# Position of the adaLN chunk products inside the tensor engine's attention work loop

A Trainium2 kernel in raw Bass, reviewed for correctness before it was run.

## The reference

~~~python
import jax, jax.numpy as jnp
from jax import lax
import numpy as np
D_MODEL = 1024
BATCH = 1
SEQ = 128
DEPTH = 4
DEC_BATCH = 1
DEC_SEQ = 512
PAST_LEN = 128
GRID_W = 64
N_MIXERS = 3
N_HEADS = 16
N_KV_HEADS = 4
HEAD_DIM = D_MODEL // N_HEADS
Q_PER_KV = N_HEADS // N_KV_HEADS
QKV_DIM = (N_HEADS + 2 * N_KV_HEADS) * HEAD_DIM
WINDOW = 128
BLOCK = 128
ROPE_THETA = 10000.0
POOL_WINDOWS = (2, 4, 8, 16)
N_POOL_GROUPS = 4
POOL_GROUP_DIM = D_MODEL // N_POOL_GROUPS
N_FFT_GROUPS = 4
FFT_GROUP_DIM = D_MODEL // N_FFT_GROUPS
D_FF = ((8 * D_MODEL // 3 + 127) // 128) * 128
CONV_W = 3
EPS = 1e-6
NEG_INF = -1e30
N_ATTN_LAYERS = (DEPTH + 2) // 3
N_POOL_LAYERS = (DEPTH + 1) // 3
N_FFT_LAYERS = DEPTH // 3
kernel_name = 'hybrid_diffusion_prefix_trunk_step'
def rmsnorm(x, g):
    xf = x.astype(jnp.float32)
    y = xf * lax.rsqrt(jnp.mean(xf * xf, axis=-1, keepdims=True) + EPS)
    return (y * g.astype(jnp.float32)).astype(x.dtype)
def ada_mods(cond, w, b):
    cond = cond.reshape(-1, D_MODEL)
    mod = (jax.nn.silu(cond) @ w + b)[:, None, :]
    return jnp.split(mod, 6, axis=-1)
def modulate(h, shift, scale):
    return h * (1 + scale) + shift
def axial_rope(x):
    L = x.shape[1]
    rows_n = L // GRID_W
    rows = jnp.repeat(jnp.arange(rows_n), GRID_W)
    cols = jnp.tile(jnp.arange(GRID_W), rows_n)
    half = HEAD_DIM // 2
    inv_freq = 1.0 / (ROPE_THETA ** (jnp.arange(0, half, 2, dtype=jnp.float32) / half))
    def rot(xp, pos):
        ang = pos.astype(jnp.float32)[:, None] * inv_freq
        cos = jnp.cos(ang)[None, :, None, :]
        sin = jnp.sin(ang)[None, :, None, :]
        x1, x2 = jnp.split(xp.astype(jnp.float32), 2, axis=-1)
        return jnp.concatenate([x1 * cos - x2 * sin, x1 * sin + x2 * cos], axis=-1)
    return jnp.concatenate([rot(x[..., :half], rows), rot(x[..., half:], cols)], axis=-1).astype(x.dtype)
def qkv_proj(h, w_qkv, q_norm, k_norm):
    B, L, _ = h.shape
    q, k, v = jnp.split(h @ w_qkv, [N_HEADS * HEAD_DIM, (N_HEADS + N_KV_HEADS) * HEAD_DIM], axis=-1)
    q = rmsnorm(q.reshape(B, L, N_HEADS, HEAD_DIM), q_norm)
    k = rmsnorm(k.reshape(B, L, N_KV_HEADS, HEAD_DIM), k_norm)
    v = v.reshape(B, L, N_KV_HEADS, HEAD_DIM)
    return q, k, v
def attend_block(qb, keys, values, masks, sink):
    scale = HEAD_DIM ** -0.5
    scores = []
    for kp, mk in zip(keys, masks):
        s = jnp.einsum('bqkgd,bskd->bkgqs', qb, kp).astype(jnp.float32) * scale
        if mk is not None:
            s = jnp.where(mk, s, NEG_INF)
        scores.append(s)
    sink_f = sink.astype(jnp.float32).reshape(1, N_KV_HEADS, Q_PER_KV, 1)
    m = sink_f
    for s in scores:
        m = jnp.maximum(m, jnp.max(s, axis=-1))
    denom = jnp.exp(sink_f - m)
    out = jnp.zeros(qb.shape, jnp.float32)
    for s, vp in zip(scores, values):
        p = jnp.exp(s - m[..., None])
        denom = denom + jnp.sum(p, axis=-1)
        out = out + jnp.einsum('bkgqs,bskd->bqkgd', p.astype(vp.dtype), vp).astype(jnp.float32)
    out = out / jnp.moveaxis(denom, -1, 1)[..., None]
    return out.astype(qb.dtype)
def context_attention(q, k, v, sink):
    B, S = q.shape[:2]
    nqb = S // BLOCK
    qg = jnp.moveaxis(q.reshape(B, nqb, BLOCK, N_KV_HEADS, Q_PER_KV, HEAD_DIM), 1, 0)
    out = lax.map(lambda qb: attend_block(qb, [k], [v], [None], sink), qg)
    return jnp.moveaxis(out, 0, 1).reshape(B, S, N_HEADS * HEAD_DIM)
def latent_attention(q, k, v, ctx_k, ctx_v, sink):
    B, L = q.shape[:2]
    nqb = L // BLOCK
    qg = jnp.moveaxis(q.reshape(B, nqb, BLOCK, N_KV_HEADS, Q_PER_KV, HEAD_DIM), 1, 0)
    pad = ((0, 0), (BLOCK, BLOCK), (0, 0), (0, 0))
    k_pad = jnp.pad(k, pad)
    v_pad = jnp.pad(v, pad)
    qi = jnp.arange(BLOCK)
    sj = jnp.arange(3 * BLOCK)
    band = jnp.abs((sj[None, :] - BLOCK) - qi[:, None]) <= WINDOW
    def one_block(args):
        n, qb = args
        kw = lax.dynamic_slice_in_dim(k_pad, n * BLOCK, 3 * BLOCK, axis=1)
        vw = lax.dynamic_slice_in_dim(v_pad, n * BLOCK, 3 * BLOCK, axis=1)
        kpos = n * BLOCK - BLOCK + sj
        mask = band & ((kpos >= 0) & (kpos < L))[None, :]
        return attend_block(qb, [kw, ctx_k], [vw, ctx_v], [mask, None], sink)
    out = lax.map(one_block, (jnp.arange(nqb), qg))
    return jnp.moveaxis(out, 0, 1).reshape(B, L, N_HEADS * HEAD_DIM)
def pool_mix(h, w, scale):
    B, L, D = h.shape
    hf = h.astype(jnp.float32)
    cs = jnp.concatenate([jnp.zeros((B, 1, D), jnp.float32), jnp.cumsum(hf, axis=1)], axis=1)
    t = jnp.arange(L)
    outs = []
    for g, win in enumerate(POOL_WINDOWS):
        lo = win // 2
        hi = win - lo - 1
        start = jnp.clip(t - lo, 0, L)
        end = jnp.clip(t + hi + 1, 0, L)
        csg = cs[..., g * POOL_GROUP_DIM:(g + 1) * POOL_GROUP_DIM]
        mean = (csg[:, end] - csg[:, start]) / (end - start).astype(jnp.float32)[None, :, None]
        outs.append(mean - hf[..., g * POOL_GROUP_DIM:(g + 1) * POOL_GROUP_DIM])
    pooled = jnp.stack(outs, axis=2).astype(h.dtype)
    mixed = jnp.einsum('blgc,gcd->blgd', pooled, w).reshape(B, L, D)
    return mixed * scale
def fourier_mix(h, w):
    B, L, D = h.shape
    hg = h.astype(jnp.float32).reshape(B, L, N_FFT_GROUPS, FFT_GROUP_DIM)
    f = jnp.fft.fft2(hg, axes=(1, 3), norm='ortho').real
    return f.reshape(B, L, D).astype(h.dtype) @ w
def conv_ffn(h, w_in, conv_w, conv_b, w_out):
    u = h @ w_in
    up = jnp.pad(u, ((0, 0), (1, 1), (0, 0)))
    u = up[:, :-2] * conv_w[0] + up[:, 1:-1] * conv_w[1] + up[:, 2:] * conv_w[2] + conv_b
    gate, val = jnp.split(u, 2, axis=-1)
    return (jax.nn.silu(gate) * val) @ w_out
def trunk(x, cond, ctx_k_cache, ctx_v_cache, weights):
    (norm_mix, norm_ffn, ada_w, ada_b, attn_w_qkv, attn_q_norm, attn_k_norm, attn_sink, attn_w_o,
     pool_w, pool_scale, fnet_w, ffn_w_in, ffn_conv_w, ffn_conv_b, ffn_w_out) = weights
    is_latent = ctx_k_cache is not None
    ks, vs = [], []
    for i in range(DEPTH):
        kind, j = i % N_MIXERS, i // N_MIXERS
        sh1, sc1, g1, sh2, sc2, g2 = ada_mods(cond, ada_w[i], ada_b[i])
        h = modulate(rmsnorm(x, norm_mix[i]), sh1, sc1)
        if kind == 0:
            q, k, v = qkv_proj(h, attn_w_qkv[j], attn_q_norm[j], attn_k_norm[j])
            if is_latent:
                o = latent_attention(axial_rope(q), axial_rope(k), v,
                                     ctx_k_cache[:, j], ctx_v_cache[:, j], attn_sink[j])
            else:
                o = context_attention(q, k, v, attn_sink[j])
                ks.append(k)
                vs.append(v)
            mix = o @ attn_w_o[j]
        elif kind == 1:
            mix = pool_mix(h, pool_w[j], pool_scale[j])
        else:
            mix = fourier_mix(h, fnet_w[j])
        x = x + g1 * mix
        h = modulate(rmsnorm(x, norm_ffn[i]), sh2, sc2)
        x = x + g2 * conv_ffn(h, ffn_w_in[i], ffn_conv_w[i], ffn_conv_b[i], ffn_w_out[i])
    return x, ks, vs
def setup_inputs(seed: int = 0) -> dict:
    key = jax.random.key(seed)
    ks = jax.random.split(key, 24)
    def nrm(k, shape, scale=1.0):
        return jax.random.normal(k, shape, jnp.float32) * scale
    cache_shape = (DEC_BATCH, N_ATTN_LAYERS, PAST_LEN, N_KV_HEADS, HEAD_DIM)
    return {
        'x_prompt': nrm(ks[0], (BATCH, SEQ, D_MODEL)),
        'x_sample': nrm(ks[1], (DEC_BATCH, DEC_SEQ, D_MODEL)),
        'cache_k': nrm(ks[2], cache_shape),
        'cache_v': nrm(ks[3], cache_shape),
        'c': nrm(ks[4], (DEC_BATCH, D_MODEL)),
        'c_ctx': nrm(ks[5], (D_MODEL,)),
        'norm_mix': 1.0 + nrm(ks[6], (DEPTH, D_MODEL), 0.1),
        'norm_ffn': 1.0 + nrm(ks[7], (DEPTH, D_MODEL), 0.1),
        'ada_w': nrm(ks[8], (DEPTH, D_MODEL, 6 * D_MODEL), 0.5 * D_MODEL ** -0.5),
        'ada_b': nrm(ks[9], (DEPTH, 6 * D_MODEL), 0.02),
        'attn_w_qkv': nrm(ks[10], (N_ATTN_LAYERS, D_MODEL, QKV_DIM), D_MODEL ** -0.5),
        'attn_q_norm': 1.0 + nrm(ks[11], (N_ATTN_LAYERS, HEAD_DIM), 0.1),
        'attn_k_norm': 1.0 + nrm(ks[12], (N_ATTN_LAYERS, HEAD_DIM), 0.1),
        'attn_sink': nrm(ks[13], (N_ATTN_LAYERS, N_HEADS)),
        'attn_w_o': nrm(ks[14], (N_ATTN_LAYERS, N_HEADS * HEAD_DIM, D_MODEL), (N_HEADS * HEAD_DIM) ** -0.5),
        'pool_w': nrm(ks[15], (N_POOL_LAYERS, N_POOL_GROUPS, POOL_GROUP_DIM, POOL_GROUP_DIM), POOL_GROUP_DIM ** -0.5),
        'pool_scale': 1.0 + nrm(ks[16], (N_POOL_LAYERS, D_MODEL), 0.1),
        'fnet_w': nrm(ks[17], (N_FFT_LAYERS, D_MODEL, D_MODEL), D_MODEL ** -0.5),
        'ffn_w_in': nrm(ks[18], (DEPTH, D_MODEL, 2 * D_FF), D_MODEL ** -0.5),
        'ffn_conv_w': nrm(ks[19], (DEPTH, CONV_W, 2 * D_FF), CONV_W ** -0.5),
        'ffn_conv_b': nrm(ks[20], (DEPTH, 2 * D_FF), 0.02),
        'ffn_w_out': nrm(ks[21], (DEPTH, D_FF, D_MODEL), D_FF ** -0.5),
    }
def reference(x_prompt, x_sample, cache_k, cache_v, c, c_ctx, norm_mix, norm_ffn, ada_w, ada_b,
              attn_w_qkv, attn_q_norm, attn_k_norm, attn_sink, attn_w_o, pool_w, pool_scale, fnet_w,
              ffn_w_in, ffn_conv_w, ffn_conv_b, ffn_w_out):
    weights = (norm_mix, norm_ffn, ada_w, ada_b, attn_w_qkv, attn_q_norm, attn_k_norm, attn_sink,
               attn_w_o, pool_w, pool_scale, fnet_w, ffn_w_in, ffn_conv_w, ffn_conv_b, ffn_w_out)
    y_prompt, ctx_ks, ctx_vs = trunk(x_prompt, c_ctx, None, None, weights)
    new_cache_k = jnp.stack(ctx_ks, axis=1)
    new_cache_v = jnp.stack(ctx_vs, axis=1)
    y_sample, _, _ = trunk(x_sample, c, cache_k, cache_v, weights)
    return (y_prompt, y_sample, new_cache_k, new_cache_v)
_drawn_inputs = setup_inputs
def setup_inputs(seed=0):
    import zlib
    import numpy as np
    out = dict(_drawn_inputs(seed))
    spreads = {}
    factors = {'cache_k': 3.174, 'attn_q_norm': 8.0, 'attn_sink': 8.0, 'ffn_conv_b': 5.079}
    for name, (base, spread) in spreads.items():
        noise = np.random.default_rng([zlib.crc32(name.encode()), seed]).standard_normal(out[name].shape)
        drawn = base * np.exp(spread * noise) if base else spread * noise
        out[name] = __import__('jax').numpy.asarray(drawn.astype(out[name].dtype))
    for name, factor in factors.items():
        out[name] = (out[name] * factor).astype(out[name].dtype)
    return out
~~~

## The kernel before

This version passed the check below.

Parts that the change does not touch are left out, as marked.

~~~python
from contextlib import ExitStack
import numpy as np
import concourse.bass as bass
from concourse import mybir
F32 = mybir.dt.float32
F32R = mybir.dt.float32r
ALU = mybir.AluOpType
ACT = mybir.ActivationFunctionType
P = 128
D = 1024
KT = D // P
LAT, CTX = 512, 128
LAT0, CTX0 = 1, 514
NT = 642
TAIL = 256
MAIN = NT - TAIL
DEPTH = 4
KINDS = ("attn", "pool", "fnet", "attn")
HD = 64
NHEADS = 16
FCH = 258
FEVEN = FCH + CTX
ONE_BANKS = (7, 0, 1, 2, 3)
P_BANK, Q_BANK, E_BANK = 4, 5, 6
FF = 2816
FT = FF // P
HALF = FT // 2
AW = 256
NCH = 6 * D // AW
CT = AW // P
EPS = 1e-6
NEG = -1e30
WINDOWS = (2, 4, 8, 16)
REACH = 8
POOL_SPAN = [(max(P * b - REACH, 0), min(P * (b + 1) + REACH, LAT)) for b in range(LAT // P)]
POOL_AT = (0, P + REACH, P + REACH, 2 * P + 3 * REACH, 3 * P + 4 * REACH)
POOL_COLS = 4 * P + 4 * REACH
MIX_UNITS = {"attn": 20, "pool": 0, "fnet": 8}
FFN_UNITS = 2 * (2 * HALF + KT)
FIRST_CHUNKS = 2 * D // AW
FIRST_PAIRS = FIRST_CHUNKS // 2
FIRST_BATCHES = FIRST_PAIRS + 1
X_PARTS = ((0, 2), (2, 4), (4, 8))
FIRST_OUTPUT = {39: (0, 1, 2), 40: (3, 4), 41: (5,), 42: (6, 7)}
IDLE_TILES = {"pool": 17, "fnet": 23}
UP_ROWS = 10
DOWN_PAIRS = (8, 6)
HALF_TURNS = UP_ROWS + DOWN_PAIRS[0]
LAYER_TURNS = HALF_TURNS + UP_ROWS + DOWN_PAIRS[1]
SECOND_TILE = UP_ROWS + 2 * DOWN_PAIRS[0]
COND_COLS = 62
ROW_COLS = 32
SHIFT_AT = (0, CTX0 - 1)
SHIFTS = slice(0, CTX0, CTX0 - 1)
# ... lines 55 to 58 left out
STREAMS = ((LAT0, LAT, 0), (CTX0, CTX, 1))
# ... lines 60 to 71 left out
def build(nc, t):
    with ExitStack() as ctx:
        def sb(name, shape, dt=F32, stack=None):
            return (stack or ctx).enter_context(nc.sbuf_tensor(name, shape, dt))
        def sem(name):
            return ctx.enter_context(nc.semaphore(name))
# ... lines 78 to 168 left out
        with ExitStack() as a:
            first_w = [sb(f"first_w{c}", [P, KT, AW], F32, a) for c in range(2, FIRST_CHUNKS)]
        stage_store = sb("stage_store", [P, 64 * 256 + 64])
        assert stage_store is not None and tmp_store is not None
        ps = ctx.enter_context(nc.psum_tensor("ps", [P, 8, 512], F32))
        INV_LAT, INV_CTX = 4, 5
        SUMS = slice(256, 266)
        ADA_APART = ps[:, 6, 0:AW], ps[:, 7, 0:CT * ROW_COLS]
        ADA_SHARED = ps[:, 7, 0:AW], ps[:, 7, AW:AW + CT * ROW_COLS]
# ... lines 178 to 219 left out
        ada_in = [sem(f"ada_in{s}") for s in range(2)]
        first_in = [sem(f"first_in{c}") for c in range(2, FIRST_CHUNKS)]
        cond_in = sem("cond_in")
        wide_in = sem("wide_in")
# ... lines 224 to 287 left out
        def explicit(layer, second):
            return KINDS[layer] in ("pool", "fnet") and not second
        def z_product(s):
            return ps[:].rearrange("p b n -> p (b n)")[:, (4 + 2 * s) * 512:(4 + 2 * s) * 512 + 5 * P]
# ... lines 292 to 303 left out
        COND_CONSTS = ((cond_act, "cond"), (pick, "pick"), (ada_bias, "ada_bias"), (gains, "gains"))
        CONSTS = ((pool_scale, "pool_scale"),
                  (two_heads, "two_heads"), (ident, "ident"),
                  (head_gain, "head_gain"), (sink, "sink"))
        JOINED = ((LAT0, CTX0 - LAT0, 0), (CTX0, CTX, 1))
        N_SETUP = 7
        STAGE_IN = (5, 5, 5, 10)
        TOKEN_BLOCKS = [LAT0 + P * n for n in range(LAT // P)] + [CTX0]
        KEYS = ((128, 384), (0, 384), (0, 384), (128, 384), (128, 256))
        FIRST_KEYS = (0, 0, 1, 2, 4)
        CACHED = (384, 384, 384, 0)
        SPAN = ((128, 512), (0, 512), (0, 512), (0, 384), (128, 256))
        BLOCKS = ((1, 2, 3), (0, 1, 2, 3), (0, 1, 2, 3), (0, 1, 2), (1,))
        WORK = [(nb, tile) for nb in range(5) for tile in range(KT)]
# ... lines 318 to 323 left out
        def first_chunk(p):
            return (p + FIRST_PAIRS) % FIRST_CHUNKS
        def x_part(kk):
            return next(n for n, (_, end) in enumerate(X_PARTS) if kk < end)
        def chunk_of_work(layer, w):
            c = FIRST_CHUNKS + (w - 3 if w < 5 else w // 2 - 1)
            return c if layer == 0 and (w in (3, 4) or w % 2 == 0 and w >= 6) and c < NCH else None
        def score_bank(i):
# ... lines 332 to 338 left out
        def _(sp):
            def load_unit(u, par, k, src):
                if not isinstance(u, int) or u >= 2:
                    sp.wait_ge(lo_made, u - 1)
                sp.dma_start(w_raw[par][:, 0:k, :], src).then_inc(raw_in[par], 16)
# ... lines 344 to 347 left out
            def load_chunk(c, par, src):
                if not isinstance(c, int) or c >= 2:
                    sp.wait_ge(ada_mm, c - 1)
                sp.dma_start(ada_w[par][:], src).then_inc(ada_in[par], 16)
# ... lines 352 to 378 left out
            for dst, src in CONSTS:
                sp.dma_start(dst[:], t[src]).then_inc(const_in, 16)
            for p in range(4, FIRST_CHUNKS):
                load_first(p)
            load_units(2, 2)
            sp.dma_start(conv[:], t["conv"]).then_inc(conv_in, 16)
            sp.dma_start(cond_wide[:], t["cond_wide"]).then_inc(wide_in, 16)
            sp.wait_ge(ada_mm, FIRST_CHUNKS)
            for layer, kind in enumerate(KINDS):
                u0 = UNIT0[layer]
# ... lines 389 to 399 left out
                for n in range(MIX_UNITS[kind]):
                    if n >= (2 if layer else 4):
                        load_units(u0 + n, 1)
                    if layer == 0 and n in (2, 3):
                        load_chunk(FIRST_CHUNKS + n - 2, n % 2, chunk_rows(FIRST_CHUNKS + n - 2))
                    if kind == "attn" and n == 13:
                        sp.wait_ge(qk_ready, 10 * (a + 1))
# ... lines 407 to 409 left out
                        if layer == 0:
                            for c in range(FIRST_CHUNKS + 2, NCH):
                                load_chunk(c, c % 2, chunk_rows(c))
                if layer + 1 < DEPTH and KINDS[layer + 1] == "pool":
                    sp.wait_ge(o_done, 40 * (a + 1))
                    sp.dma_start(pool_tab[:], t["pool_tab"]).then_inc(pool_in, 16)
                for half in range(2):
# ... lines 417 to 422 left out
                    for n in range(2 * HALF):
                        load_units(ub + n, 1)
                        if kind == "pool" and not half and n == 1:
                            sp.wait_ge(row_used, turns_in(layer, 0) + 1)
                            sp.dma_start(ada_w[0][:], t["w_pool"]).then_inc(w_pool_in, 16)
# ... lines 428 to 445 left out
        def _(pool):
# ... lines 447 to 458 left out
            for layer in range(DEPTH):
                for second in (False, True):
                    m = 2 * layer + second
                    for kk in range(1, KT if m else 1):
# ... lines 463 to 469 left out
                        else:
                            pool.tensor_tensor(sq_sum[:], sq_sum[:], sq[kk % 2][:], ALU.add).then_inc(sq_added, 1)
                    if KINDS[layer] == "attn" and not second:
                        a = layer // 3
                        w0 = 40 * a
# ... lines 475 to 491 left out
        def _(pe):
# ... lines 493 to 507 left out
            def unit(u, par, k, rhs, ready=None, prior=None, middle=None, at=None, frees=False, plain=False,
                     between=None):
                pe.wait_ge(lo_made, u + 1)
                if prior is None or not isinstance(prior, int) or prior > 0:
                    pe.wait_ge(taken[par], prior)
                for kk in range(k):
                    if middle and kk == (k // 2 if at is None else at):
                        middle()
                    if between and kk in between:
# ... lines 517 to 570 left out
            def keep_warm(n, out, tile=None):
                tile = ident[:] if tile is None else tile
                for _ in range(n):
                    pe.matmul(out, tile, tile, start=True, stop=True)
            def sum_squares(layer, second):
# ... lines 576 to 580 left out
                if second and KINDS[layer] == "attn":
                    pe.wait_ge(ol_made, 40 * (layer // 3 + 1))
                if not lone:
                    block_sums(sq_sum, ones[:], 1).then_inc(sum_done, 1)
                    return
# ... lines 586 to 615 left out
            def turn_heads(layer, i):
                turn_back(RMS0[layer] + 1 + i, 2)
            def chunk_turn(c):
                return c // 2 if c < 2 else c // 2 - (FIRST_CHUNKS - 2) // 2
            def ada_multiply(batch, b, par, turn, out=ADA_APART):
                if 2 <= batch < FIRST_BATCHES:
                    weights = first_w[batch + b - 2]
                    pe.wait_ge(first_in[batch + b - 2], 16)
                else:
                    weights = ada_w[par]
                    pe.wait_ge(ada_in[par], turn * 16 + 16)
                first = isinstance(b, int) and b == 0
                if first and batch:
                    pe.wait_ge(ada_row, batch)
                    pe.wait_ge(ada_done, batch)
                for r in range(2):
                    for j in range(4):
                        mm = pe.matmul(out[0][32 * j:32 * j + 32, :],
                                       cond_act[:, 4 * r + j, bass.ds(b * 2, ROW_COLS)],
                                       weights[:, 4 * r + j, :], start=(first and r == 0), stop=(r == 1),
                                       skip_group_check=True)
                mm.then_inc(ada_mm, 1)
            def ada_turn(batch, out=ADA_APART):
                pe.wait_ge(ada_row, batch + 1)
                for n in range(CT):
                    mm = pe.matmul(out[1][:, n * ROW_COLS:(n + 1) * ROW_COLS], ada_rows[:, n * P:(n + 1) * P],
                                   pick[:], start=True, stop=True)
                mm.then_inc(ada_col, 1)
            pe.wait_ge(setup_done, N_SETUP)
            pe.wait_ge(cond_made, 1)
            pe.wait_ge(cond_in, 16 * len(COND_CONSTS))
            ada_multiply(0, 0, 0, 0)
            keep_warm(1, ps[:, INV_LAT, 0:P], ada_w[0][:, 0, 0:P])
            ada_turn(0)
            keep_warm(7, ps[:, INV_LAT, 0:P], ada_w[0][:, 0, 0:P])
            for j in range(1, FIRST_PAIRS):
                ada_multiply(j, 0, j % 2, 0)
                keep_warm(1, ps[:, INV_LAT, 0:P], ada_w[0][:, 0, 0:P])
                ada_turn(j)
                first_tiles(CT * j - 2)
                first_tiles(CT * j - 1)
            ada_multiply(FIRST_PAIRS, 0, 0, 0)
            first_tiles(KT - 2)
            ada_multiply(FIRST_PAIRS, 1, 0, 0)
            first_tiles(KT - 1)
            sum_squares(0, False)
            ada_multiply(FIRST_PAIRS, 2, 0, 0)
            ada_multiply(FIRST_PAIRS, 3, 0, 0)
            pe.wait_ge(const_in, 16 * len(CONSTS))
            keep_warm(3, ps[:, 7, 3 * P:4 * P])
            ada_turn(FIRST_PAIRS)
            turn_back(0)
            keep_warm(2, ps[:, 6, 3 * P:4 * P])
            shift_products(0)
            keep_warm(3, ps[:, 7, 3 * P:4 * P])
            shift_products(1)
            pe.wait_ge(shift_put, 1)
            for layer, kind in enumerate(KINDS):
                u0 = UNIT0[layer]
                if explicit(layer, False):
                    sum_squares(layer, False)
                    turn_back(rms_base(layer, False))
                    keep_warm(IDLE_TILES[kind], ps[:, 7, 3 * P:4 * P])
                if kind == "attn":
                    a = layer // 3
                    if layer:
                        first_units(u0, layer, False)
                    w0 = 40 * a
                    def scores(w):
                        nb, tile = WORK[w - w0]
                        ga = tile // 4
                        if w == w0:
                            pe.wait_ge(stage_in, 16 * STAGE_IN[layer])
                        if w - w0 in (0, 3):
                            wait_taken(pe, u0 + (11 if w > w0 else 10))
                        elif w == w0 + 1:
                            pe.wait_ge(q_root, 2 * (a + 1))
                        else:
                            pe.wait_ge(max_made, w - 1)
                        pe.wait_ge(qk_ready, 10 * a + tile + 3)
                        for hd in range(2):
                            rows = slice(HD * hd, HD * hd + HD)
                            q = qkv[rows, Q0 + tile, TOKEN_BLOCKS[nb]:TOKEN_BLOCKS[nb] + P]
                            out = ps[:, score_bank(w - w0) + hd, :]
                            lo, hi = KEYS[nb]
                            first = TOKEN_BLOCKS[FIRST_KEYS[nb]]
                            mm = pe.matmul(out[:, lo:hi], q, qkv[rows, K0 + ga, first:first + hi - lo],
                                           start=True, stop=True)
                            if nb < 4:
                                mm = pe.matmul(out[:, CACHED[nb]:CACHED[nb] + P], q, ck[rows, ga, :],
                                               start=True, stop=True)
                            mm.then_inc(s_done, 1)
                    def turn_values(v):
                        pe.wait_ge(qkv_out, 12 * a + V0 + v + 1)
                        if v or a:
                            pe.wait_ge(v_ready, 2 * a + v)
                        for tb in range(5):
                            at = TOKEN_BLOCKS[tb]
                            mm = pe.transpose(ps[:, 6 + tb // 4, (tb % 4) * P:(tb % 4 + 1) * P],
                                              qkv[:, V0 + v, at:at + P], ident[:])
                        mm.then_inc(v_turned, 1)
                    places = {2: {6: lambda: sum_heads(layer, 0)}, 3: {4: lambda: sum_heads(layer, 1)},
                              6: {7: lambda: sum_queries(layer, 0)}, 7: {5: lambda: turn_queries(layer, 0)},
                              10: {7: lambda: sum_queries(layer, 1)},
                              11: {1: lambda: turn_queries(layer, 1), 4: lambda: scores(w0),
                                   6: lambda: scores(w0 + 1)}}
                    for n in range(2, 12):
                        unit(u0 + n, n % 2, KT, h_tiles, None, (u0 + n) // 2, between=places.get(n))
                        if n in (2, 3):
                            turn_heads(layer, n - 2)
                    def turn(w):
                        nb, _ = WORK[w - w0]
                        for hd in range(2):
                            pe.wait_ge(p_ready, 2 * w + hd + 1)
                            if w == w0:
                                pe.wait_ge(max_made, w0 + 2)
                            if w - w0 >= 1:
                                pe.wait_ge(pt_made, 2 * (w - 1) + hd + 1)
                            for b in BLOCKS[nb]:
                                mm = pe.transpose(ps[:, 4 + hd, b * P:(b + 1) * P],
                                                  prob[(w - w0) % 3][:, hd, b * P:(b + 1) * P], ident[:])
                            mm.then_inc(t_done, 1)
                    def values(w):
                        nb, tile = WORK[w - w0]
                        ga = tile // 4
                        if w - w0 >= 2 or (w > w0 and layer == 0):
                            pe.wait_ge(ol_made, w - 1 if layer else w)
                        if w == w0:
                            pe.wait_ge(v_ready, 2 * (a + 1))
                        pe.wait_ge(pt_made, 2 * w + 2)
                        for b in BLOCKS[nb]:
                            for hd in range(2):
                                kv = slice(HD * (2 * ga + hd), HD * (2 * ga + hd + 1))
                                own = KEYS[nb][0] <= b * P < KEYS[nb][1]
                                v = v_tok[:, FIRST_KEYS[nb] + b - KEYS[nb][0] // P, kv] if own else cv[:, kv]
                                mm = pe.matmul(out_bank(layer, w)[HD * hd:HD * hd + HD, :], v,
                                               probT[(w - w0) % 3][hd][:, b * P:(b + 1) * P],
                                               start=(b == BLOCKS[nb][0]), stop=(b == BLOCKS[nb][-1]))
                        mm.then_inc(o_done, 1)
                    def first_output(kk):
                        if kk == 0:
                            pe.wait_ge(lo_made, u0 + 13)
                            pe.wait_ge(max_made, w0 + 39)
                        pe.wait_ge(ol_made, w0 + 4 * KT + kk + 1)
                        mm = products(0, kk, h_tiles(kk), kk == 0, kk == KT - 1)
                        if kk == KT - 1:
                            mm.then_inc(unit_done, 1)
                    scores(w0 + 2)
                    keep_warm(3, ps[:, 7, 3 * P:4 * P])
                    turn_values(0)
                    turn(w0)
                    scores(w0 + 3)
                    turn(w0 + 1)
                    pe.wait_ge(v_ready, 2 * a + 1)
                    keep_warm(2, ps[:, 7, 3 * P:4 * P])
                    turn_values(1)
                    for w in range(w0 + 3, w0 + 43):
                        if w + 1 < w0 + 40:
                            scores(w + 1)
                        values(w - 3)
                        if w - w0 <= 40:
                            turn(w - 1)
                        c = chunk_of_work(layer, w)
                        if c is not None:
                            ada_multiply(FIRST_BATCHES, c - FIRST_CHUNKS, c % 2, chunk_turn(c), ADA_SHARED)
                        if layer == 0 and w == 36:
                            ada_turn(FIRST_BATCHES, ADA_SHARED)
                        for kk in FIRST_OUTPUT.get(w - w0, ()):
                            first_output(kk)
                    for n in range(13, 20):
                        unit(u0 + n, n % 2, KT, h_tiles, None, (u0 + n) // 2, frees=(n == 19),
                             plain=(n == 19))
                elif kind == "pool":
                    def group_product(n):
                        par, g = n % 2, n // 2
                        pe.wait_ge(w_pool_in, 16)
                        pe.wait_ge(hh_made, KT * 2 * layer + 2 * g + 2)
                        pe.wait_ge(rstd_made, 2 * layer + 1)
                        if n >= 2:
                            pe.wait_ge(z_made, n - 1)
                        for tb in range(5):
                            at = TOKEN_BLOCKS[tb]
                            for kk in range(2):
                                mm = pe.matmul(ps[:, 4 + 2 * par + tb // 4, (tb % 4) * P:(tb % 4 + 1) * P],
                                               h_whole[:, 2 * g + kk, at:at + P], ada_w[0][:, n, kk * P:(kk + 1) * P],
                                               start=(kk == 0), stop=(kk == 1))
                        mm.then_inc(z_done, 1)
                    def pooling(n):
                        par, g = n % 2, n // 2
                        pe.wait_ge(pool_in, 16)
                        pe.wait_ge(z_made, n + 1)
                        if n < 2:
                            wait_taken(pe, u0 - 2 + n)
                        else:
                            pe.wait_ge(pool_taken, n - 1)
                        for tb in range(5):
                            t0, t1 = POOL_SPAN[tb] if tb < 4 else (0, CTX)
                            mm = pe.matmul(ps[:, 2 * par + tb // 4, t0:t1], z[par][:, tb * P:(tb + 1) * P],
                                           pool_tab[:, g, POOL_AT[tb]:POOL_AT[tb] + t1 - t0],
                                           start=(tb in (0, 4)), stop=(tb in (3, 4)), skip_group_check=True)
                        mm.then_inc(pool_done, 1)
                    for g in range(4):
                        group_product(2 * g)
                        group_product(2 * g + 1)
                        pooling(2 * g)
                        pooling(2 * g + 1)
                else:
                    def stage_one(g):
                        pe.wait_ge(hl_made, low_base(layer, False) + 2 * g + 2)
                        for tb in range(5):
                            if g and tb < 4:
                                pe.wait_ge(ab_low, 4 * (g - 1) + tb + 1)
                            elif g:
                                pe.wait_ge(ab_high, 5 * g)
                            at = TOKEN_BLOCKS[tb]
                            for kk in range(2):
                                for n, (hx, tab) in enumerate(((h_hi, tab_hi), (h_hi, tab_lo), (h_lo, tab_hi))):
                                    mm = pe.matmul(ps[:, ONE_BANKS[tb], 0:FCH], hx[:, 2 * g + kk, at:at + P],
                                                   tab[:, kk, :], start=(kk == 0 and n == 0),
                                                   stop=(kk == 1 and n == 2))
                            mm.then_inc(one_done, 1)
                    def stage_two(g):
                        s = g % 2
                        pe.wait_ge(ab_low, 4 * g + 4)
                        pe.wait_ge(ab_high, 5 * g + 5)
                        if g:
                            pe.wait_ge(even_copied, g)
                            pe.wait_ge(folded_made, 2 * g)
                            pe.wait_ge(middle_put, 2 * g)
                        for bank, col, rows, first, part in ((P_BANK, 0, P, 2, 0), (Q_BANK, P, P, 6, P),
                                                             (E_BANK, 2 * P, 1, 2, 0)):
                            pe.matmul(ps[0:rows, bank, FCH:FEVEN], ab_ctx[s][:, col:col + rows],
                                      ctx_tab[:, part:part + P], start=True, stop=True)
                            for tb in range(4):
                                for n, (ab, tab) in enumerate(((ab_hi[s], tab_hi), (ab_hi[s], tab_lo),
                                                               (ab_lo[s], tab_hi))):
                                    mm = pe.matmul(ps[0:rows, bank, 0:FCH], ab[:, tb, col:col + rows],
                                                   tab[:, first + tb, :], start=(tb == 0 and n == 0),
                                                   stop=(tb == 3 and n == 2), skip_group_check=True)
                            mm.then_inc(two_done, 1)
                    pe.wait_ge(tabl_made, 2)
                    stage_one(0)
                    stage_one(1)
                    pe.wait_ge(tabl_made, 10)
                    pe.wait_ge(ctx_tab_in, 16)
                    stage_two(0)
                    stage_one(2)
                    stage_two(1)
                    stage_one(3)
                    stage_two(2)
                    stage_two(3)
                    def folded(kk):
                        pe.wait_ge(fold_low, kk + 1)
                    for n in range(KT):
                        unit(u0 + n, n % 2, KT, h_tiles, folded if n == 0 else None, (u0 + n) // 2,
                             frees=(n == KT - 1), plain=(n == KT - 1))
                last = layer + 1 == DEPTH
                for half in range(2):
                    ub = u0 + MIX_UNITS[kind] + half * (2 * HALF + KT)
                    fl0 = (2 * layer + half) * HALF
                    if half == 0:
                        first_units(ub, layer, True)
                    else:
                        unit(ub, 0, KT, h_tiles, None, ub // 2)
                        unit(ub + 1, 1, KT, h_tiles, None, ub // 2)
                    with pe.Fori(0, HALF // 2) as i:
                        for n in range(4):
                            u = ub + 2 + n
                            unit(i * 4 + u, n % 2, KT, h_tiles, None, i * 2 + u // 2)
                    def gated(kk):
                        pe.wait_ge(fl_made, fl0 + kk + 2)
                    unit(ub + 2 * HALF, 0, HALF, f_tiles, gated, (ub + 2 * HALF) // 2)
                    unit(ub + 2 * HALF + 1, 1, HALF, f_tiles, None, (ub + 2 * HALF) // 2)
                    with pe.Fori(0, KT // 2 - 2) as i:
                        for n in range(2):
                            u = i * 2 + (ub + 2 * HALF + 2 + n)
                            unit(u, n, HALF, f_tiles, None, i + (ub + 2 * HALF + 2) // 2)
                    for n in range(KT - 2, KT):
                        u = ub + 2 * HALF + n
                        unit(u, n % 2, HALF, f_tiles, None, u // 2, plain=(half and n == KT - 1))
        @block.scalar
        def _(act):
            def split_hi(u, par, k, turn):
                if not isinstance(u, int) or u >= 2:
                    act.wait_ge(unit_done, u - 1)
                act.wait_ge(raw_in[par], turn * 16 + 16)
                act.activation(w_hi[par][:, 0:k, :], w_raw[par][:, 0:k, :], ACT.Copy).then_inc(hi_made, 1)
            def tail_copy(u, par):
                act.wait_ge(unit_done, u + 1)
                act.activation(tail[par][:], ps[:, 2 * par + 1, TAIL:2 * TAIL], ACT.Copy).then_inc(tail_copied, 1)
            def no_tail(u):
                wait_taken(act, u - 1)
                act.sem_inc(tail_copied, 1)
            def split_next(u, plain=False):
                if plain:
                    no_tail(u)
                else:
                    tail_copy(u, u % 2)
                if u + 2 < len(units):
                    split_hi(u + 2, u % 2, units[u + 2][0], (u + 2) // 2)
            def square_free(layer, second, kk):
                m = 2 * layer + second
                if kk == 0:
                    if m:
                        act.wait_ge(sum_done, m)
                elif kk >= 3:
                    act.wait_ge(sq_added, (KT - 1) * m + kk - 2)
                elif m:
                    act.wait_ge(sq_added, (KT - 1) * m)
                    if second and KINDS[layer] == "attn":
                        act.wait_ge(heads_summed, 4 * (layer // 3 + 1))
            def square(kk, src):
                dst = sq_sum if kk == 0 else sq[kk % 2]
                act.activation(dst[:], src, ACT.Square).then_inc(sq_made, 1)
            def square_tile(layer, second, kk):
                if layer == 0 and not second:
                    act.wait_ge(x_in[x_part(kk)], 16)
                elif KINDS[layer] == "pool" and second:
# ... lines 934 to 977 left out
            def norm(layer, second, first=0):
                m = 2 * layer + second
                if not explicit(layer, second):
                    gained(layer, second, range(first, KT))
                if m:
# ... lines 983 to 1013 left out
            for u in range(2):
                tail_copy(u, u)
            act.wait_ge(ada_done, FIRST_BATCHES)
            act.activation(first_shift[:, :, 0, :], mods[0][:, 0:KT, :], ACT.Copy).then_inc(shift_high, 1)
            act.wait_ge(unit_done, 2)
# ... lines 1019 to 1023 left out
            for layer, kind in enumerate(KINDS):
# ... lines 1025 to 1193 left out
                for half in range(2):
# ... lines 1195 to 1223 left out
                    else:
# ... lines 1225 to 1235 left out
                        for n in range(KT - 2, KT):
                            if not explicit(layer + 1, False):
                                gained(layer + 1, False, range(3) if n == KT - 2 else range(3, KT - 1))
                            split_next(ud + n, n == KT - 1)
                            square_tile(layer + 1, False, n)
        @block.vector
        def _(dve):
# ... lines 1243 to 1307 left out
            def gain(layer, second):
                m = 2 * layer + second
                md = mods[layer % 2]
                dve.wait_ge(ada_done, FIRST_BATCHES + 1)
                if layer:
                    dve.wait_ge(row_put, turns_in(layer, 0) + 1)
# ... lines 1314 to 1316 left out
                dve.wait_ge(gain_made, m + FIRST_PAIRS)
                if KINDS[layer] == "pool" and not second:
                    own.link(dve.tensor_tensor(pool_gate[:], md[:, 16:16 + KT, :], pool_scale[:], ALU.mult))
            def first_mods(j):
# ... lines 1321 to 1353 left out
            def norm(layer, second, first=0):
# ... lines 1355 to 1358 left out
                if first == 0:
                    gain(layer, second)
                if not explicit(layer, second):
                    gained_low(layer, second, range(first, KT))
                if m:
                    invert(r, 1)
                if KINDS[layer] == "fnet" and not second:
                    split_tables(range(4))
                dve.wait_ge(inv_turned, r + 1)
# ... lines 1368 to 1470 left out
            invert(0, 1)
            ada_copy(FIRST_PAIRS, FIRST_CHUNKS)
            ada_add(FIRST_PAIRS, 0, 0, FIRST_PAIRS)
            dve.wait_ge(ada_done, FIRST_BATCHES)
            dve.wait_ge(shift_high, 1)
            dve.tensor_tensor(first_shift[:, :, 1, :], mods[0][:, 0:KT, :], first_shift[:, :, 0, :].bitcast(F32),
# ... lines 1477 to 1481 left out
            for layer, kind in enumerate(KINDS):
# ... lines 1483 to 1491 left out
                if kind == "attn":
# ... lines 1493 to 1603 left out
                    for w in range(w0 + 3, w0 + 44):
# ... lines 1605 to 1612 left out
                        if layer == 0 and w == 35:
                            ada_copy(FIRST_BATCHES, NCH, ADA_SHARED)
                        if layer == 0 and w == 37:
                            ada_add(FIRST_BATCHES, 0, FIRST_CHUNKS, NCH - FIRST_CHUNKS, ADA_SHARED)
                    if layer == 0:
                        dve.wait_ge(ada_done, FIRST_BATCHES + 1)
                    mixed(u0 + 12, layer, gate)
                else:
# ... lines 1621 to 1697 left out
                for half in range(2):
# ... lines 1699 to 1706 left out
                    with dve.Fori(0, HALF // 2 - 1) as i:
                        own.enter(i, 4)
                        for n in range(1, 5):
                            rescale(i * 4 + (ub + n), n % 2)
                            if n % 2:
                                split_lo(i * 4 + (ub + n + 2), n % 2, KT)
                                late(n - 1, i)
                                if not last:
                                    up_dots(i * 2 + n // 2, layer, half)
                            else:
# ... lines 1717 to 1720 left out
                    for n in range(2 * HALF - 5, 2 * HALF - 1):
                        rescale(ub + n, n % 2)
                        if n % 2:
                            split_lo(ub + n + 2, n % 2, KT if n + 2 < 2 * HALF else HALF)
                            late(n - 1)
                            if not last:
                                up_dots(n // 2, layer, half)
                        else:
# ... lines 1729 to 1739 left out
                    for n in range(2):
                        update(ud + n, n, n, gate)
                        split_next(ud + n)
                        if not last:
                            down_pair(n, n, 0, layer, half)
                    with dve.Fori(0, KT // 2 - 2) as i:
                        for n in range(2):
                            update(i * 2 + (ud + 2 + n), n, i * 2 + (2 + n), gate)
                            if not last:
                                down_pair(i * 2 + (2 + n), n, i + 1, layer, half)
                            split_lo(i * 2 + (ud + 4 + n), n, HALF)
                    early = half and not last and not explicit(layer + 1, False)
                    for n in range(KT - 2, KT):
                        if early and n == KT - 2:
# ... lines 1754 to 1757 left out
                        split_next(ud + n)
                        if not last and n < DOWN_PAIRS[half]:
                            down_pair(n, n % 2, n // 2, layer, half)
def shape_constants():
# ... lines 1762 to 1804 left out
def lay_out(i):
# ... lines 1806 to 1832 left out
    q_gain = np.tile(i["attn_q_norm"], (1, 2))
    head_gain = np.stack([q_gain, np.tile(i["attn_k_norm"], (1, 2)), q_gain[:, partner]], -1)
# ... lines 1835 to 1859 left out
def kernel(**inputs):
# ... lines 1861 to 1866 left out
    t = {k[3:]: nc.dram_tensor(k, v.shape, F32, kind="ExternalInput").ap() for k, v in arrays.items()}
    for name, shape in (("y", (P, KT, NT)), ("new_k", (2, P, 2, CTX)), ("new_v", (2, P, 2, CTX))):
        t[name] = nc.dram_tensor(f"out_{name}", shape, F32, kind="ExternalOutput").ap()
# ... lines 1870 to 1876 left out
~~~

## The change

In layer 0 the remaining adaLN weight chunks are multiplied by the conditioning vector in between attention work items, so their tensor time hides in the attention loop. The change issues each chunk's `ada_multiply` right after the next item's `scores` and ahead of `values(w - 3)` and `turn(w - 1)`. Those two calls wait for softmax and copy results from other engines, so independent chunk products ahead of them should fill the tensor engine's wait. The chunk schedule, weight loads, accumulation bank and final turn stay as they were.

~~~diff
--- before.py
+++ after.py
@@ -771,14 +771,14 @@
                     turn_values(1)
                     for w in range(w0 + 3, w0 + 43):
                         if w + 1 < w0 + 40:
                             scores(w + 1)
+                        c = chunk_of_work(layer, w)
+                        if c is not None:
+                            ada_multiply(FIRST_BATCHES, c - FIRST_CHUNKS, c % 2, chunk_turn(c), ADA_SHARED)
                         values(w - 3)
                         if w - w0 <= 40:
                             turn(w - 1)
-                        c = chunk_of_work(layer, w)
-                        if c is not None:
-                            ada_multiply(FIRST_BATCHES, c - FIRST_CHUNKS, c % 2, chunk_turn(c), ADA_SHARED)
                         if layer == 0 and w == 36:
                             ada_turn(FIRST_BATCHES, ADA_SHARED)
                         for kk in FIRST_OUTPUT.get(w - w0, ()):
                             first_output(kk)
~~~

## The check

The check is the build for the chip, then a run in the instruction-level simulator with its race detector on. The run must end, and the outputs must be finite and agree with the reference within bounds. The ways it can end:

A. it passes
B. a data race: two accesses to the same memory (SBUF, PSUM or DRAM) that nothing orders, a PSUM bank conflict among them
C. a semaphore race: a wait that different increments can meet, or an increment or clear that is not ordered with a wait and can change what the wait sees
D. deadlock or hang: instructions wait on each other for ever, whether the build finds the cycle, the simulator stops, or the run times out
E. NaN or inf turns up in an output or on the way
F. wrong values: finite, but they differ from the reference by more than the check allows
G. a read of memory that was never written or still holds another tile's data, or an access out of bounds
H. the build refuses the kernel: no space, an operand or instruction that the hardware rules do not allow, or a check of the builder such as low-precision accumulation
I. the chip stops the program with an error

## The review, before the run

Only PE program order changes. Any guarantee the chunk products inherited from waits inside `values(w - 3)` or `turn(w - 1)` in the same trip is now lost.

**Chunk schedule.** `chunk_of_work` gives c=8 at w=3, c=9 at w=4, c=10 at w=6, and so on to c=23 at w=32. That is 16 chunks, so `ada_mm` still reaches `NCH` = 24. DVE's `ada_copy` at its w=35 and PE's `ada_turn` at w=36 still follow the last chunk. Layer 3 gets `None`, so its order is unchanged.

**Weights in SBUF.** `ada_multiply` waits `ada_in[par]` at `turn * 16 + 16`; c=8 and c=9 give turn 1 and wait for 32. `load_chunk` reuses a buffer only after `ada_mm >= c - 1`. Both are unaffected.

**Deadlock.** SP queues chunks 10 to 23 after `qk_ready >= 10`, and each load needs only older chunk products. Nothing visible makes those loads wait for `values` or `turn`, so a PE wait on `ada_in` ahead of them closes no cycle.

**Accumulation flags.** Only b=0 starts the group in bank 7; later chunks add to it. A start in bank 7 between w=3 and w=32 would clear the written bits. The layer-0 wait `ol_made >= w` for every w > w0 implies a single output bank, which must be 6. Transposes use banks 4 and 5. The score waits imply banks 0 to 3, with work 1 in 4 and 5. The sum should survive.

**Bank 7 before the first chunk.** This is the doubtful place. `turn_values(1)` writes `ps[:, 6 + tb // 4, ...]`, so its fifth token block lands in bank 7, columns 0 to 127. Another engine copies it to `v_tok` and raises `v_ready` to 2. `ADA_SHARED[0]` is `ps[:, 7, 0:AW]`, columns 0 to 255 of the same bank on all partitions.

Before the change, PE at w=3 ran `scores(4)`, `values(0)`, `turn(2)`, then chunk 8. `values(0)` contains `if w == w0: pe.wait_ge(v_ready, 2 * (a + 1))`. That wait, meant for `v_tok`, also kept chunk 8 off bank 7 until the copy had ended.

Now PE runs `turn_values(1)`, `scores(4)`, chunk 8, `values(0)`. The waits in between are:
- `scores(4)`: `max_made >= 3`, covering works 0 to 2, and `qk_ready >= 7`.
- `ada_multiply`: `ada_in[0] >= 32`, and for b=0 `ada_row >= 5` and `ada_done >= 5`, both met before attention.

None names the second `v_ready`. The explicit one ahead of `turn_values(1)` is `pe.wait_ge(v_ready, 2 * a + 1)`, which covers only the first value turn. It sits before a `keep_warm` into bank 7, so this hazard was guarded there.

`max_made >= 3` could help only if the second value copy precedes the max of work 2 on the same engine. PE issues `scores(2)` before either value turn, and `turn_values(1)` comes after `turn(w0 + 1)`. The max of work 2 can therefore run much earlier. DVE's loop starts at w0+3, which suggests maxes 0 to 2 belong to the prologue. The copy code is not shown, so an order through it cannot be excluded.

Without such an order, PE writes bank 7 while the copy may still read it. That is an overwrite of unread data and an access to one bank and quadrant by two engines, which the Trainium skill's PSUM page calls a collision. `scores(4)` may take longer than the copy, but elapsed time is not an ordering for the race detector.

At w=4, chunk 9 follows `values(0)`, so only the first chunk is exposed. Numerics, shapes and dtypes are unchanged.

Least trusted: chunk 8 at w=3 against the reader of `turn_values(1)` in bank 7.

A 22%, B 68%, C 1%, D 3%, E 1%, F 3%, G 1%, H 0.5%, I 0.5%.

Forecast: B.

## The result

The version failed with a data race.

~~~text
PsumBankConflict: PSUM bank conflict (core 0): PE WRITE(ps) and the earlier DVE READ(ps) both use PSUM bank 7, partitions 0-31, and nothing orders them: the earlier instruction is DVE instruction #183 and engine PE is only synchronized with DVE instructions through #181. Two engines may not access one 2048-byte PSUM bank within the same 32-partition quadrant at the same time, reads included and whether or not their bytes overlap (here partitions 0-127 on DVE and 0-31 on PE): the bank is one single-ported RAM per partition and the hardware does not arbitrate. On trn2 the NEFF runs to completion and NRT reports TRAINIUM_NC_ERROR_TYPE_PSUM_COLLISION (NRT_EXEC_COMPLETED_WITH_ERR, code 1004), a colliding read can return corrupted data and a colliding Activation or DVE write is mostly dropped; measured for every pairing of a PE write, an Activation read or write and a DVE read or write in one block, clean across quadrants and across banks. Order the two with a semaphore wait, or put them on different banks. (neuron-cc's scheduler fences such pairs, in a pass concourse does not run; Tile serializes the accesses to each PSUM bank.)
Prior Instruction I-16439 : DVE TensorCopy out=[dt.float32@v_tok_set+1152:[[1280, 128], [1, 128]]] in=[dt.float32@ps_set+3584:[[4096, 128], [1, 128]]]  update:S[v_ready]++1
Current Instruction I-2167 :  PE Matmult wait:S[ada_done]>=5 out=[dt.float32@ps_set+3584:[[4096, 32], [1, 256]]] in=[dt.float32@ada_w0_set:[[2048, 128], [1, 256]], dt.float32@cond_act_set:[[496, 128], [1, 32]]] start_tensor_calc=True stop_tensor_calc=False tile_size=(128, 32) tile_position=(0, 0) 
~~~

## The repair

A later version passed the same check. Against the failing version:

~~~diff
--- before.py
+++ after.py
@@ -768,18 +768,19 @@
                     turn(w0 + 1)
                     pe.wait_ge(v_ready, 2 * a + 1)
                     keep_warm(2, ps[:, 7, 3 * P:4 * P])
                     turn_values(1)
                     for w in range(w0 + 3, w0 + 43):
                         if w + 1 < w0 + 40:
                             scores(w + 1)
                         c = chunk_of_work(layer, w)
                         if c is not None:
+                            pe.wait_ge(v_ready, 2 * (a + 1))
                             ada_multiply(FIRST_BATCHES, c - FIRST_CHUNKS, c % 2, chunk_turn(c), ADA_SHARED)
                         values(w - 3)
                         if w - w0 <= 40:
                             turn(w - 1)
                         if layer == 0 and w == 36:
                             ada_turn(FIRST_BATCHES, ADA_SHARED)
                         for kk in FIRST_OUTPUT.get(w - w0, ()):
                             first_output(kk)
                     for n in range(13, 20):
~~~

## Why

**The two instructions.** The prior instruction is a DVE TensorCopy that reads `ps_set+3584` and writes `v_tok_set+1152`. A bank is 512 fp32 columns, and 7 × 512 = 3584, so it reads bank 7, columns 0 to 127, on 128 partitions. A row of `v_tok` is 1280 elements. If that row is five token blocks of 256 columns, 1152 is 4 × 256 + 128: the fifth block, second half. That is the second value tile, transposed by `turn_values(1)` into `ps[:, 6 + tb // 4, ...]` at tb = 4.

The current instruction is a PE Matmult into the same start, 32 partitions by 256 columns. Its weights are `ada_w0`, so the chunk is even. `start_tensor_calc=True` requires b = 0, and `ada_done>=5` is the `if first and batch` wait with batch = `FIRST_BATCHES` = 4 + 1. This is chunk 8, which `chunk_of_work` gives at w = 3.

**Why they are unordered.** Before the change, the w = 3 trip ran `scores(4)`, `values(0)`, `turn(2)`, then chunk 8. `values(0)` holds the line `if w == w0: pe.wait_ge(v_ready, 2 * (a + 1))`. The copy itself raises `v_ready` (`update:S[v_ready]++1`), so that wait also kept PE off bank 7 until the copy ended.

The change moved `ada_multiply` ahead of `values(w - 3)`. Now the waits between `turn_values(1)` and chunk 8 are these:
- `max_made >= 3` and `qk_ready >= 7` in `scores(4)`;
- `ada_in[0] >= 32`, `ada_row >= 5` and `ada_done >= 5` in `ada_multiply`.

None of them covers the copy. The tool puts it in numbers: the copy is DVE #183, and PE is synchronized only through #181. The earlier `pe.wait_ge(v_ready, 2 * a + 1)` asks for 1, which the first value tile's copy satisfies.

This is more than a shared bank. The matmul's columns 0 to 255 on partitions 0 to 31 contain columns that the copy reads, so PE could overwrite transposed values before they reach `v_tok`.

**The repair.** One line is added before the chunk product: `pe.wait_ge(v_ready, 2 * (a + 1))`. In layer 0, a = 0, so it waits for 2, which the second tile's copy supplies. The increment is attached to the reading instruction, so the wait is a true order between the read and the overwrite. It cures the fault and does not merely silence the check.

It adds no cycle. The passing version before the change met the same wait at the same point, as the first wait of `values(0)` after `scores(4)`, and the repaired version passed. The line is executed for all 16 chunks, but only chunk 8 needs it. From w = 4 on, PE has already passed the same wait inside `values(w0)`, and the semaphore is not seen to fall. The chunk product keeps its new place ahead of `values`; nothing else in the repair differs.

**Not settled.** DVE #181 is not identified, so which PE wait reached it is unknown. The run stopped at this first conflict, but the repaired version's pass shows that no other race was reported once this one was ordered. Whether the new position saves time is not shown.

## On a chip

Yes, it could do harm: the Trainium skill's PSUM page says two engines in one bank and quadrant at once raise a collision error and that colliding readers mostly get wrong data. Here the columns overlap too, so a late copy would also move chunk products into `v_tok`, as the two access patterns in the tool message show. Whether the two really meet in time on a chip is not shown; `scores(4)` runs on PE between `turn_values(1)` and chunk 8.

## The review in hindsight

The forecast was right, and it named the pair that the tool reported: chunk 8 at w = 3 against the reader of `turn_values(1)` in bank 7. The deciding step was to list the waits left between the two once `values(0)` had moved behind the chunk, and to see that `if w == w0: pe.wait_ge(v_ready, 2 * (a + 1))` had been guarding bank 7 as well as `v_tok`.

It also tested a possible rescue, `max_made >= 3`, and declined to count on it because PE issues `scores(2)` before both value turns and the copy's code was left out. The tool's #183 against #181 confirms that this wait did not reach the copy. Its remark that only the first chunk is exposed agrees with the repair, whose wait has work to do only there. It did not name the engine that makes the copy; the message shows DVE. No real flaw is visible.

## What to carry to other kernels

When a block is moved ahead of a call, list every wait inside that call, and ask which buffers each one protects for the moved block as well as for the call itself. A wait written for an SBUF result can be the only thing that orders the reuse of the PSUM bank it was copied from. Check by bank and quadrant, look closely at the first trip, and put the wait the moved block needs next to that block, on a semaphore that covers the last access, for each other engine that reads or writes the bank.
